# A change to a kernel

A Trainium2 kernel in raw Bass for eight cores. Each change is traced through the code before it is run; then its result is given, and at the end why.

## The inputs

From the reference program:

~~~python
D_MODEL = 2048
BATCH = 2
SEQ = 4096
DEPTH = 4
PLE_DIM = 256
ATTN_WIDTH = D_MODEL // 2
POOL_WIDTH = D_MODEL - ATTN_WIDTH
HEAD_DIM = 64
N_HEADS = ATTN_WIDTH // HEAD_DIM
N_KV_HEADS = max(1, N_HEADS // 8)
KV_GROUP = N_HEADS // N_KV_HEADS
WINDOW = 128
BLOCK = WINDOW
POOL_WINDOWS = (2, 4, 8, 16)
N_POOL_GROUPS = len(POOL_WINDOWS)
POOL_GROUP_DIM = POOL_WIDTH // N_POOL_GROUPS
REL_BUCKETS = 32
REL_MAX_DIST = 128
LN_EPS = 1e-5
DEEPNORM_ALPHA = (2.0 * DEPTH) ** 0.25
DEEPNORM_BETA = (8.0 * DEPTH) ** -0.25
Q_COLS = N_HEADS * HEAD_DIM
KV_COLS = N_KV_HEADS * HEAD_DIM
SPLIT_SIZES = (Q_COLS, KV_COLS, KV_COLS, ATTN_WIDTH, POOL_WIDTH, POOL_WIDTH)
SPLIT_POINTS = tuple(int(c) for c in np.cumsum(SPLIT_SIZES)[:-1])
IN_COLS = int(sum(SPLIT_SIZES))
def setup_inputs(seed: int = 0) -> dict:
    key = jax.random.key(seed)
    ks = jax.random.split(key, 14)
    f32 = jnp.float32
    x = jax.random.normal(ks[0], (BATCH, SEQ, D_MODEL), f32)
    p = jax.random.normal(ks[1], (DEPTH, BATCH, SEQ, PLE_DIM), f32)
    w_in = jax.random.normal(ks[2], (DEPTH, D_MODEL, IN_COLS), f32) * D_MODEL ** -0.5
    b_in = jax.random.normal(ks[3], (DEPTH, IN_COLS), f32) * 0.02
    w_out = jax.random.normal(ks[4], (DEPTH, D_MODEL, D_MODEL), f32) * (D_MODEL ** -0.5 * DEEPNORM_BETA)
    attn_sinks = jax.random.normal(ks[5], (DEPTH, N_HEADS), f32) * 0.5
    rel_bias = jax.random.normal(ks[6], (REL_BUCKETS, N_HEADS), f32) * 0.1
    w_pool = jax.random.normal(ks[7], (DEPTH, N_POOL_GROUPS, POOL_GROUP_DIM, POOL_GROUP_DIM), f32) * POOL_GROUP_DIM ** -0.5
    pool_scale = 1.0 + 0.1 * jax.random.normal(ks[8], (DEPTH, POOL_WIDTH), f32)
    w_ple = jax.random.normal(ks[9], (DEPTH, PLE_DIM, D_MODEL), f32) * PLE_DIM ** -0.5
    w_gate_ple = jax.random.normal(ks[10], (DEPTH, D_MODEL, D_MODEL), f32) * D_MODEL ** -0.5
    ln_gain = 1.0 + 0.02 * jax.random.normal(ks[11], (DEPTH, D_MODEL), f32)
    ln_bias = 0.02 * jax.random.normal(ks[12], (DEPTH, D_MODEL), f32)
    return {"x": x, "p": p, "w_in": w_in, "b_in": b_in, "w_out": w_out,
            "attn_sinks": attn_sinks, "rel_bias": rel_bias, "w_pool": w_pool,
            "pool_scale": pool_scale, "w_ple": w_ple, "w_gate_ple": w_gate_ple,
            "ln_gain": ln_gain, "ln_bias": ln_bias}
~~~

## The kernel

This version passes the check below. Parts that the changes do not touch are left out, as marked.

~~~python
import math
from contextlib import ExitStack
import numpy as np
import concourse.bass as bass
import concourse.mybir as mybir
from concourse.bass_utils import run_bass_kernel_spmd
F32 = mybir.dt.float32
BF16 = mybir.dt.bfloat16
U8 = mybir.dt.uint8
I32 = mybir.dt.int32
AF = mybir.ActivationFunctionType
ALU = mybir.AluOpType
AX = mybir.AxisListType
ESZ = {F32: 4, BF16: 2, U8: 1, I32: 4}
D = 2048
DC = 16
DEPTH = 4
B, S = 2, 4096
NCORES = 8
CHUNK = 1024
HALO = 512
T = CHUNK + HALO
NBLK = T // 128
KEEP = (NBLK - 1) * 128
ALPHA = (2.0 * DEPTH) ** 0.25
LN_EPS = 1e-5
SPLIT = 7
POOL_WINDOWS = (2, 4, 8, 16)
BIG = 1e30
NA = 34
CHUNK_AT = {"k": 0, "v": 1, "q": 2, "ga": 10, "u": 18, "gp": 26}
C_Q, C_K, C_GA, C_U, C_GP, C_PS, C_GAIN, C_BIAS, NCOL = 0, 8, 9, 17, 25, 33, 41, 57, 73
NSLOT = 5
ARENA_BYTES = 211456
class Arena:
    def __init__(self, tensor, size):
        self.t = tensor
        self.size = size
        self.top = 0
    def alloc(self, nbytes):
        off = (self.top + 31) // 32 * 32
        self.top = off + nbytes
        assert self.top <= self.size, ("SBUF arena overflow", self.top, self.size)
        return off
    def view(self, off, shape, dtype):
        n = int(np.prod(shape)) * ESZ[dtype]
        v = self.t[:, off:off + n].bitcast(dtype)
        if len(shape) == 1:
            return v
        names = "abcde"[:len(shape)]
        pat = "p (" + " ".join(names) + ") -> p " + " ".join(names)
        kw = {names[i]: shape[i] for i in range(len(shape) - 1)}
        return v.rearrange(pat, **kw)
    def new(self, shape, dtype):
        n = int(np.prod(shape)) * ESZ[dtype]
        off = self.alloc(n)
        return self.view(off, shape, dtype)
class Signal:
    def __init__(self, nc, stack, name, keys):
        self.sem = stack.enter_context(nc.semaphore(name))
        self.at = {k: i + 1 for i, k in enumerate(keys)}
        self.n = 0
    def __getitem__(self, key):
        return self.sem, self.at[key]
    def up(self, key):
        self.n += 1
        assert self.at[key] == self.n, key
        return self.sem, 1
class Landing:
    def __init__(self, nc, stack, name):
        self.sem = stack.enter_context(nc.semaphore(name))
        self.n = 0
    def up(self):
        self.n += 1
        return self.sem, 16
    def nth(self, n):
        return self.sem, 16 * n
ADD_AT = 3
NROOT = 15
class Slot:
    def __init__(self, kind, idx):
        self.kind, self.idx = kind, idx
        self.map = []
        self.square, self.add, self.part, self.root = [], [], [], []
        self.score, self.turn, self.value = [], [], []
class Pass:
    def __init__(self, l, half):
        self.l, self.half = l, half
        self.b0, self.b1 = (l + 1, SPLIT) if half == "A" else (SPLIT, NBLK)
        self.nb = self.b1 - self.b0
        self.N = 128 * self.nb
        self.hal = 128 if half == "A" else 0
        self.wide = self.hal + self.N
        self.x0 = 128 * (self.b0 - 1)
        self.key0 = 0 if half == "A" else 1
        self.edge = 128 * (4 - self.b0) if half == "A" else None
        self.subs = [(j, i) for j in range(8) for i in range(self.nb)]
        seq = [("k", 0), ("v", 0), ("q", 0)]
        for j in range(8):
            a = "u" if j % 2 == 0 else "gp"
            ab = (j, j + 1) if j % 2 == 0 else (j - 1, j)
            seq += [(a, ab[0]), ("ga", j), ("g", 2 * j), (a, ab[1])]
            seq += [("q", j + 1)] if j < 7 else []
            seq += [("g", 2 * j + 1)]
        self.slots = [Slot(*k) for k in seq]
        last = len(seq) - 1
        for s in self.slots:
            if s.kind == "ga" and s.idx in (1, 3, 5):
                s.map.append(s.idx - 1)
            if s.kind == "q" and s.idx in (2, 4, 6):
                s.map.append(s.idx - 1)
        self.slots[-1].map = [6, 7]
        for d in range(16):
            self.slots[2 + d].square.append(d)
            self.slots[ADD_AT + d].add.append(d)
        for k in range(3):
            self.slots[25 + 4 * k].part.append(k)
            for i in range(4):
                self.slots[25 + 4 * k + i].root += [(k, 4 * i + m) for m in range(4) if 4 * i + m < NROOT]
        self.late = []
        lowest = [3 + max(6 * j - 1, 0) for j, _ in self.subs]
        latest = [last - 1] * len(self.subs)
        for n in reversed(range(len(self.subs) - 1)):
            latest[n] = max(latest[n + 1] - 1, lowest[n])
        at = 2
        for n, low in enumerate(lowest):
            at = min(max(at + 1, low, 3 + n * 45 // (len(self.subs) - 1)), latest[n])
            self.slots[at].score.append(n)
            self.slots[min(at + 2, last)].turn.append(n)
            (self.slots[at + 3].value if at + 3 <= last else self.late).append(n)
def pool_steps(p):
    return [2 + 2 * (pg + 2) + (2 if p.half == "A" else 0) - (0 if p.half == "A" else 1) for pg in range(4)]
def splits(n):
    return [(a, min(a + 512, n)) for a in range(0, n, 512)]
def build_program(n_layers):
    L = n_layers
    assert L == DEPTH
    nc = bass.Bass("TRN2", target_bir_lowering=False)
    def dram(name, shape, kind="ExternalInput"):
        return nc.dram_tensor(name, list(shape), F32, kind=kind).ap()
    xT_d = dram("xT", [DC, 128, T])
    pT_d = dram("pT", [L, 128, 2, T])
    wA_d = dram("wA", [L, NA, 128, 2048])
    wP_d = dram("wP", [L, 4, 128, 512])
    wG_d = dram("wG", [L, DC, 128, 2048])
    wO_d = dram("wO", [L, DC, 128, 2048])
    wE_d = dram("wE", [L, DC, 128, 256])
    cols_d = dram("cols", [128, L * NCOL])
    sink_d = dram("sink", [128, L * 16])
    vbias_d = dram("vbias", [128, L * 128])
# ... lines 151 to 157 left out
    arena_t = stack.enter_context(nc.sbuf_tensor("arena", [128, ARENA_BYTES], U8))
    psum_t = stack.enter_context(nc.psum_tensor("psum", [128, 8, 512], F32))
    A = Arena(arena_t, ARENA_BYTES)
    x_off = A.alloc(DC * KEEP * 4)
    X = A.view(x_off, [DC, KEEP], F32)
    rxh = A.alloc(24576)
    rab = A.alloc(24576)
    ET = A.new([16, 256], BF16)
    KT = A.new([2, 7 * 128], BF16)
    VT = A.new([7, 2, 128], BF16)
    WS = A.new([NSLOT, 2048], BF16)
    Q_off = A.alloc(2 * 1280)
    SC = A.new([2, 2, 257], F32)
    PR = A.new([2, 2, 256], BF16)
    PTT = A.new([2, 2, 256], BF16)
# ... lines 173 to 176 left out
    WE = A.new([2, 256], BF16)
    WP = A.new([512], BF16)
    COLS = A.new([L, NCOL], F32)
    HALF = A.new([L, 24], F32)
    SINK = A.new([L, 8, 2], F32)
    VB = A.new([2, 128], F32)
    FLAG = A.new([8], F32)
    NEGF = A.new([1], F32)
    INVC = A.new([4, 16], F32)
    IDF = A.new([128], F32)
    IDENT = A.new([128], BF16)
    ONEF = A.new([128], F32)
    ONE = A.new([2], BF16)
    NEGM = A.new([2, 2], F32)
    SUM = A.new([2, 2], F32)
    REC = A.new([2, 2], F32)
    UC = A.new([8, 16], F32)
    ST = A.new([16], F32)
    VAR, TMP, RS, MR = (A.new([8], F32) for _ in range(4))
    def ring(s):
        return psum_t[:, 2 * s:2 * s + 2, :].rearrange("p a b -> p (a b)")
    score_bank = psum_t[:, 4, :]
    spare_bank = psum_t[:, 4:6, :].rearrange("p a b -> p (a b)")
    turn_bank = psum_t[:, 6, 0:256].bitcast(BF16).rearrange("p (a b) -> p a b", a=2)
    stat_bank = psum_t[:, 6, :]
    sums_bank = psum_t[:, 5, :].rearrange("p (a b) -> p a b", a=2)
    value_bank = psum_t[:, 7, :]
    passes = [Pass(l, h) for l in range(L) for h in "AB"]
    first, final = passes[0], passes[-1]
    no = {p: i for i, p in enumerate(passes)}
    def prev(p):
        return passes[no[p] - 1] if no[p] else None
    def xh(p, dc, a, b):
        if p is first:
            return A.view(x_off, [DC, KEEP * 2], BF16)[:, dc, KEEP * 2 - p.wide + a:KEEP * 2 - p.wide + b]
        return A.view(rxh, [DC, p.wide], BF16)[:, dc, a:b]
    def ab(p, j):
        return A.view(rab, [DC, p.N], BF16)[:, j, :]
    def big_tile(p, k):
        if p is first:
            return A.view(gt_off + k * 3072 if k < 3 else rxh, [768], F32)
        return A.view(gt_off + k * 2560, [p.N], F32)
    def gate_a(p, j):
        return big_tile(p, j % 2)
    def th_tile(p):
        return big_tile(p, 2)
    def gate_p(p, jb):
        return big_tile(p, 3 if jb < 7 else 0)
    def q_tile(p, j):
        if p is first:
            return A.view(rxh + 3072 + (j % 2) * 1536, [768], BF16)
        return A.view(Q_off + (j % 2) * 1280, [p.N], BF16)
    def u_tile(p):
        return A.view(rxh + 6144 if p is first else u_off, [16 + p.N], F32)
    def t_tile(p, k):
        if p is first:
            return A.view(rxh + 9312 + k * 1600, [400], F32)
        return A.view(t_off + k * 1344, [336], F32)
    def p_tile(p):
        return A.view(rxh + 12544 if p is first else pt_off, [2, p.N], BF16)
    def y_tile(k, dch):
        return A.view(gt_off + k * 2560, [2, final.N], BF16)[:, dch % 2, :]
    def diag_tile(k):
        return A.view(gt_off + 5120 + k * 2560, [final.N], F32)
    def sums(q, k):
        if q is first:
            return A.view((rxh, rab)[k] + 20480, [6, 128], F32)
        if q is final:
            return A.view((gt_off + 5120, rab + 20480)[k], [q.nb, 128], F32)
        return X[:, 5 * k:5 * k + q.nb, 0:128]
    def squares(q, d):
        if q is first:
            return [(0, 4, A.view(rxh + 23552, [4, 128], BF16)), (4, 6, A.view(rab + 23552, [2, 128], BF16))]
        at = 128 * (d % 2)
        return [(0, q.nb, A.view(x_off, [DC, KEEP * 2], BF16)[:, 10:10 + q.nb, at:at + 128])]
    def root_tile(q, k, n):
        if q is first:
            return A.view((rxh, rab)[k] + 23552, [2, 128], F32)[:, 0:n, :]
        return X[:, 10 + 2 * k:10 + 2 * k + n, 0:128]
    def blocks(v):
        return v.rearrange("p (a b) -> p a b", b=128)
    def stat_parts(q):
        return [(a, min(a + 2, q.nb)) for a in range(0, q.nb, 2)]
    def diff_tile(p, j):
        return ab(p, 8 + (j + 2 if j < 6 else j))
    def edge_table(p):
        return A.view(rxh + 20480 if p is first else rab + 23552, [2, 256], BF16)
    def xrow(p, d):
        return X[:, d, p.x0:p.x0 + p.N]
    chunks, through = [], []
    for p in passes:
        for s in p.slots:
            chunks.append((p, s.kind, s.idx))
            through.append((p, s.kind, s.idx))
            if s.kind == "g":
                through.append((p, "e", s.idx))
            through += [(p, "map", jb) for jb in s.map if jb < 7]
        for d in range(DC):
            chunks.append((p, "o", d))
            through.append((p, "o", d))
    through += [(final, "r", 0), (final, "mr", 0)]
    chunk_no = {k: n for n, k in enumerate(chunks)}
    through_no = {k: n for n, k in enumerate(through)}
    def bank(key):
        return ring(through_no[key] % 2) if key in through_no else spare_bank
    def sig(name, keys):
        return Signal(nc, stack, name, list(keys))
    of_subs = [(p, n) for p in passes for n in range(len(p.subs))]
    slots = [(p, s) for p in passes for s in p.slots]
    th_users = [(p, s.kind, s.idx) for p, s in slots if s.kind in ("ga", "gp", "g")]
    th_no = {k: n for n, k in enumerate(th_users)}
    u_order = [(p, s.idx) for p, s in slots if s.kind == "u"]
    rows = [(p, d) for p in passes for d in range(DC)]
    sub_no = {k: i for i, k in enumerate(of_subs)}
    two_heads = [(p, n, hd) for p, n in of_subs for hd in range(2)]
    edges = [(p, n) for p, n in of_subs if p.half == "A" and p.b0 + p.subs[n][1] == 4]
    def normed_at(d):
        return [0, 1] if d == 0 else [d + 1] if d < DC - 1 else []
    def copied_at(q, d):
        if q is first and d in (13, 14):
            return [13, 14] if d == 14 else []
        return normed_at(d - 1) if d else []
    chunk_mm = sig("chunk_mm", chunks)
    ple_mm = sig("ple_mm", rows)
    map_mm = sig("map_mm", [(p, jb) for p in passes for jb in range(8)])
    score_mm = sig("score_mm", of_subs)
    turn_mm = sig("turn_mm", of_subs)
    value_mm = sig("value_mm", of_subs)
    stat_mm = sig("stat_mm", range(DC))
    spread_mm = sig("spread_mm", ("r", "mr"))
    sums_mm = sig("sums_mm", [(p, k) for p in passes[:-1] for k in range(len(stat_parts(p)))])
    k_out = sig("k_out", [(p, hd) for p in passes for hd in range(2)])
    q_out = sig("q_out", [(p, j) for p in passes for j in range(8)])
    u_out = sig("u_out", u_order)
    th_out = sig("th_out", th_users)
    gate_in = sig("gate_in", [k for k in th_users if k[1] != "g"])
    prob_exp = sig("prob_exp", two_heads)
    turn_out = sig("turn_out", of_subs)
    row_sq = sig("row_sq", [(p, d) for p, d in rows if p is not final])
    y_hi = sig("y_hi", range(DC))
    y_sq = sig("y_sq", range(DC))
# ... lines 318 to 320 left out
    table = sig("table", ["et"])
    v_out = sig("v_out", passes)
    carry = sig("carry", [(p, w) for p in passes if p.half == "A" for w in "kv"])
    ple_sum = sig("ple_sum", rows)
    th_done = sig("th_done", th_users)
    pool_step = sig("pool_step", [(p, j, k) for p, j in u_order for k in range(pool_steps(p)[j // 2])])
    b_out = sig("b_out", [(p, jb) for p in passes for jb in range(8)])
    edge_in = sig("edge_in", [(p, n, k) for p, n in edges for k in range(2)])
    score_in = sig("score_in", [(p, n, k) for p, n in of_subs for k in ("sink", 0, 1)])
    prob_rec = sig("prob_rec", of_subs)
    prob_out = sig("prob_out", two_heads)
    a_out = sig("a_out", of_subs)
    y_out = sig("y_out", rows)
    xh_out = sig("xh_out", [(p, d) for p in passes[2:] for d in range(DC)])
    stat_step = sig("stat_step", range(16))
    root_step = sig("root_step", [(p, k, i) for p in passes[:-1] for k in range(len(stat_parts(p))) for i in range(NROOT)])
    row_sum = sig("row_sum", [(p, d, k) for p, d in rows if p is not final for k in range(2)])
    ln_mul = sig("ln_mul", rows)
    ln_sub = sig("ln_sub", rows)
    const_in = Landing(nc, stack, "in_const")
    table_in = Landing(nc, stack, "in_table")
    xh_in = {(p, k): Landing(nc, stack, "in_xh%d_%d" % (no[p], k)) for p in passes[:2] for k in range(8)}
    x_in = {(p, k): Landing(nc, stack, "in_x%d_%d" % (no[p], k)) for p in passes[:2] for k in range(4)}
    w_in = [Landing(nc, stack, "in_w%d" % k) for k in range(NSLOT)]
    we_in = [Landing(nc, stack, "in_we%d" % k) for k in range(2)]
    wp_in = Landing(nc, stack, "in_wp")
    pt_in = Landing(nc, stack, "in_pt")
    vb_in = [Landing(nc, stack, "in_vb%d" % l) for l in range(L)]
    out_done = Landing(nc, stack, "out")
    NCONST = 6
    def last_sub(p):
        return p, len(p.subs) - 1
    def sub_before(p, n, k=1):
        i = sub_no[p, n] - k
        return of_subs[i] if i >= 0 else None
    def pe_program(pe):
        def free_bank(key):
            n = through_no[key]
            if n < 2:
                return
            p, kind, idx = through[n - 2]
            if kind == "k":
                pe.wait_ge(*k_out[p, 1])
            elif kind == "v":
                pe.wait_ge(*v_out[p])
            elif kind == "q":
                pe.wait_ge(*q_out[p, idx])
            elif kind == "u":
                pe.wait_ge(*u_out[p, idx])
            elif kind in ("ga", "gp"):
                pe.wait_ge(*gate_in[p, kind, idx])
            elif kind == "g":
                pe.wait_ge(*th_out[p, kind, idx])
            elif kind == "e":
                pe.wait_ge(*ple_sum[p, idx])
            elif kind == "map":
                pe.wait_ge(*b_out[p, idx])
            elif kind == "o":
                pe.wait_ge(*y_out[p, idx])
            else:
                pe.wait_ge(*spread_out[kind])
        def weights(key):
            n = chunk_no[key]
            pe.wait_ge(*w_in[n % NSLOT].nth(n // NSLOT + 1))
            return WS[:, n % NSLOT, :].rearrange("p (a b) -> p a b", a=DC)
        def wide_chunk(p, key, a, b):
            free_bank(key)
            W = weights(key)
            out = bank(key)
            if key[1] == "k" and no[p] >= 2:
                pe.wait_ge(*xh_out[p, DC - 1])
            for dc in range(DC):
                if key[1] == "k" and no[p] < 2 and dc % 2 == 0:
                    pe.wait_ge(*xh_in[p, dc // 2].nth(1))
                for c, d in splits(b - a):
                    mm = pe.matmul(out[:, c:d], lhsT=W[:, dc, :], rhs=xh(p, dc, a + c, a + d), start=(dc == 0), stop=(dc == DC - 1))
            mm.then_inc(*chunk_mm.up(key))
        def v_chunk(p):
            key = (p, "v", 0)
            free_bank(key)
            W = weights(key)
            out = bank(key)
            for i in range(p.wide // 128):
                for dc in range(DC):
                    mm = pe.matmul(out[:, i * 128:(i + 1) * 128], lhsT=xh(p, dc, i * 128, (i + 1) * 128), rhs=W[:, dc, :],
                                   start=(dc == 0), stop=(dc == DC - 1))
            mm.then_inc(*chunk_mm.up(key))
        def out_chunk(p, d):
            key = (p, "o", d)
            free_bank(key)
            W = weights(key)
            out = bank(key)
            order = [8, 9, 10, 11, 12, 13, 0, 1, 2, 3, 4, 5, 6, 14, 15, 7]
            for k, c in enumerate(order):
                if d == 0:
                    if k == 0:
                        pe.wait_ge(*b_out[p, 5])
                    if c == 14:
                        pe.wait_ge(*b_out[p, 7])
                    if c == 0:
                        pe.wait_ge(*a_out[p, 7 * p.nb - 1])
                    if c == 7:
                        for n in p.late:
                            values(p, n)
                        pe.wait_ge(*a_out[last_sub(p)])
                for a, b in splits(p.N):
                    mm = pe.matmul(out[:, a:b], lhsT=W[:, c, :], rhs=ab(p, c)[:, a:b], start=(k == 0), stop=(k == DC - 1))
            mm.then_inc(*chunk_mm.up(key))
        def ple(p, d):
            key = (p, "e", d)
            if d == 0:
                pe.wait_ge(*pt_in.nth(no[p] + 1))
            n = DC * no[p] + d
            pe.wait_ge(*we_in[n % 2].nth(n // 2 + 1))
            free_bank(key)
            W = WE[:, n % 2, :].rearrange("p (a b) -> p a b", a=2)
            for kc in range(2):
                for a, b in splits(p.N):
                    mm = pe.matmul(bank(key)[:, a:b], lhsT=W[:, kc, :], rhs=p_tile(p)[:, kc, a:b], start=(kc == 0), stop=(kc == 1))
            mm.then_inc(*ple_mm.up((p, d)))
        def pool_map(p, jb):
            pg = jb // 2
            W = WP.rearrange("p (a b) -> p a b", a=2)
            key = (p, "map", jb)
            pe.wait_ge(*wp_in.nth(4 * no[p] + pg + 1))
            pe.wait_ge(*pool_step[p, 2 * pg + 1, pool_steps(p)[pg] - 1])
            if key in through_no:
                free_bank(key)
            else:
                pe.wait_ge(*score_in[last_sub(p) + (1,)])
            for kc in range(2):
                for a, b in splits(p.N):
                    mm = pe.matmul(bank(key)[:, a:b], lhsT=W[:, kc, (jb % 2) * 128:(jb % 2 + 1) * 128], rhs=diff_tile(p, 2 * pg + kc)[:, a:b],
                                   start=(kc == 0), stop=(kc == 1))
            mm.then_inc(*map_mm.up((p, jb)))
        def scores(p, n):
            j, i = p.subs[n]
            if n == 0:
                pe.wait_ge(*k_out[p, 1])
                if p.half == "B":
                    pe.wait_ge(*carry[prev(p), "k"])
            pe.wait_ge(*q_out[p, j])
            if sub_before(p, n) is not None:
                pe.wait_ge(*score_in[sub_before(p, n) + (1,)])
            if n == 0 and no[p]:
                pe.wait_ge(*b_out[prev(p), 7])
            pe.matmul(score_bank, lhsT=q_tile(p, j)[:, i * 128:(i + 1) * 128], rhs=KT[:, :, i * 128:(i + 2) * 128], start=True,
                      stop=True).then_inc(*score_mm.up((p, n)))
        def turns(p, n):
            P = PR[:, sub_no[p, n] % 2]
            pe.wait_ge(*prob_out[p, n, 1])
            if sub_before(p, n) is not None:
                pe.wait_ge(*turn_out[sub_before(p, n)])
            for hd in range(2):
                for kc in range(2):
                    cols = slice(kc * 128, (kc + 1) * 128)
                    mm = pe.transpose(out=turn_bank[:, hd, cols], in_=P[:, hd, cols], identity=IDENT)
            mm.then_inc(*turn_mm.up((p, n)))
        def values(p, n):
            j, i = p.subs[n]
            PT = PTT[:, sub_no[p, n] % 2]
            if n == 0:
                pe.wait_ge(*v_out[p])
                if p.half == "B":
                    pe.wait_ge(*carry[prev(p), "v"])
            pe.wait_ge(*turn_out[p, n])
            if sub_before(p, n) is not None:
                pe.wait_ge(*a_out[sub_before(p, n)])
            for kc in range(2):
                for hd in range(2):
                    mm = pe.matmul(value_bank[:, 0:128], lhsT=VT[:, i + kc, hd, :], rhs=PT[:, hd, kc * 128:(kc + 1) * 128],
                                   start=(kc == 0 and hd == 0), stop=(kc == 1 and hd == 1))
            mm.then_inc(*value_mm.up((p, n)))
        def stats(d):
            pe.wait_ge(*y_sq[d])
            if d == 0:
                pe.wait_ge(*turn_out[last_sub(final)])
            for k in range(2):
                for i in range(final.nb):
                    mm = pe.matmul(stat_bank[:, k * final.nb + i:k * final.nb + i + 1], lhsT=y_tile(k, d)[:, i * 128:(i + 1) * 128],
                                   rhs=ONE[:, 0:1], start=(d == 0 and k == 0 and i == 0), stop=(d == DC - 1), skip_group_check=True)
            mm.then_inc(*stat_mm.up(d))
        def spread(k):
            key = (final, ("r", "mr")[k], 0)
            free_bank(key)
            pe.wait_ge(*stat_step[14 + k])
            for a, b in splits(final.N):
                mm = pe.matmul(bank(key)[:, a:b], lhsT=ONEF, rhs=diag_tile(k)[:, a:b], start=True, stop=True)
            mm.then_inc(*spread_mm.up(key[1]))
        def sum_up(q, k):
            a, b = stat_parts(q)[k]
            if k == 0:
                pe.wait_ge(*row_sum[q, DC - 1, 1])
                pe.wait_ge(*b_out[q, 7])
            else:
                pe.wait_ge(*root_step[q, k - 1, 1])
            for i in range(2):
                mm = pe.matmul(sums_bank[:, i, 0:128 * (b - a)], lhsT=ONEF, rhs=sums(q, i)[:, a:b, :], start=True, stop=True)
            mm.then_inc(*sums_mm.up((q, k)))
        pe.wait_ge(*init["ident"])
        for p in passes:
            q = prev(p)
            for s in p.slots:
                if s.kind == "v":
                    v_chunk(p)
                elif s.kind == "k":
                    wide_chunk(p, (p, "k", 0), 0, p.wide)
                elif s.kind == "u":
                    wide_chunk(p, (p, "u", s.idx), max(p.hal - 16, 0), p.wide)
                else:
                    wide_chunk(p, (p, s.kind, s.idx), p.hal, p.wide)
                for n in s.score:
                    scores(p, n)
                if s.kind == "g":
                    ple(p, s.idx)
                for n in s.turn:
                    turns(p, n)
                for jb in s.map:
                    pool_map(p, jb)
                for n in s.value:
                    values(p, n)
                for k in s.part:
                    if q is not None and k < len(stat_parts(q)):
                        sum_up(q, k)
            for d in range(DC):
                out_chunk(p, d)
                if p is final and d:
                    stats(d - 1)
        stats(DC - 1)
        spread(0)
        spread(1)
    def act_program(act):
        def col(p, k):
            return COLS[:, p.l, k:k + 1]
        def gate(p, kind, idx):
            key = (p, kind, idx)
            n = th_no[key]
            tile = gate_a(p, idx) if kind == "ga" else gate_p(p, idx)
            act.wait_ge(*chunk_mm[key])
            if kind == "ga" and idx > 1:
                act.wait_ge(*a_out[p, (idx - 1) * p.nb - 1])
            if kind == "gp" and 0 < idx < 7:
                act.wait_ge(*b_out[p, idx - 1])
            if kind == "gp" and idx == 7:
                act.wait_ge(*a_out[p, 7 * p.nb - 1])
            act.activation(out=tile, in_=bank(key)[:, 0:p.N], func=AF.Identity,
                           bias=col(p, (C_GA if kind == "ga" else C_GP) + idx)).then_inc(*gate_in.up(key))
            if n:
                act.wait_ge(*th_done[th_users[n - 1]])
            act.wait_ge(*gate_in[key])
            act.activation(out=th_tile(p), in_=tile, func=AF.Tanh, scale=0.5).then_inc(*th_out.up(key))
        def tanh(p, d):
            key = (p, "g", d)
            act.wait_ge(*chunk_mm[key])
            act.wait_ge(*th_done[th_users[th_no[key] - 1]])
            act.activation(out=th_tile(p), in_=bank(key)[:, 0:p.N], func=AF.Tanh, scale=0.5).then_inc(*th_out.up(key))
        def spread(k):
            name = ("r", "mr")[k]
            act.wait_ge(*spread_mm[name])
            act.activation(out=sums(final, 1 - k), in_=blocks(bank((final, name, 0))[:, 0:final.N]), func=AF.Copy).then_inc(*spread_out.up(name))
        def square(q, d):
            bufs = 1 if q is first else 2
            act.wait_ge(*y_out[q, d])
            if d >= bufs:
                act.wait_ge(*row_sum[q, d - bufs, 1])
            for a, b, place in squares(q, d):
                done = act.activation(out=place, in_=blocks(xrow(q, d))[:, a:b, :], func=AF.Square)
            done.then_inc(*row_sq.up((q, d)))
        def ln_final(q, d):
            act.wait_ge(*ln_sub[q, d])
            act.activation(out=xrow(q, d), in_=xrow(q, d), func=AF.Identity, bias=col(q, C_BIAS + d),
                           scale=col(q, C_GAIN + d)).then_inc(*ln_out.up((q, d)))
        act.wait_ge(*const_in.nth(NCONST))
        act.wait_ge(*init["half2"])
        for p in passes:
            q = prev(p)
            for s in p.slots:
                key = (p, s.kind, s.idx)
                if s.kind == "k":
# ... lines 600 to 602 left out
                    elif q is not None:
                        act.wait_ge(*score_mm[last_sub(q)])
                    elif no[p] == 0:
                        act.wait_ge(*init["zero"])
                    for hd in range(2):
                        half = slice(64 * hd, 64 * hd + 64)
                        act.activation(out=KT[half, hd, p.key0 * 128:p.key0 * 128 + p.wide], in_=bank(key)[half, 0:p.wide], func=AF.Identity,
                                       bias=COLS[half, p.l, C_K:C_K + 1]).then_inc(*k_out.up((p, hd)))
                elif s.kind == "q":
                    act.wait_ge(*chunk_mm[key])
                    if s.idx > 1:
                        act.wait_ge(*score_mm[p, (s.idx - 1) * p.nb - 1])
                    act.activation(out=q_tile(p, s.idx), in_=bank(key)[:, 0:p.N], func=AF.Identity,
                                   bias=col(p, C_Q + s.idx)).then_inc(*q_out.up((p, s.idx)))
# ... lines 617 to 627 left out
                for n in s.turn:
                    act.wait_ge(*turn_mm[p, n])
                    if sub_before(p, n, 2) is not None:
                        act.wait_ge(*value_mm[sub_before(p, n, 2)])
                    act.activation(out=PTT[:, sub_no[p, n] % 2], in_=turn_bank, func=AF.Copy).then_inc(*turn_out.up((p, n)))
                for n in s.score:
                    k = sub_no[p, n] % 2
                    act.wait_ge(*score_in[p, n, 1])
                    for hd in range(2):
                        act.activation(out=SC[:, k, hd, :], in_=SC[:, k, hd, :], func=AF.Exp, bias=NEGM[:, k, hd:hd + 1], scale=-1.0,
                                       accum_out=SUM[:, k, hd:hd + 1]).then_inc(*prob_exp.up((p, n, hd)))
                for d in s.square:
                    if q is not None:
# ... lines 641 to 655 left out
    def dve_program(dve):
        def gate(p, kind, idx):
            key = (p, kind, idx)
            tile = gate_a(p, idx) if kind == "ga" else gate_p(p, idx)
            dve.wait_ge(*th_out[key])
            dve.scalar_tensor_tensor(out=tile, in0=th_tile(p), scalar=1.0, in1=tile, op0=ALU.add, op1=ALU.mult).then_inc(*th_done.up(key))
        def residual(p, d):
# ... lines 663 to 669 left out
            if no[p] >= 2:
                dve.wait_ge(*ln_out[passes[no[p] - 2], d])
            dve.wait_ge(*ple_sum[p, d])
            dve.scalar_tensor_tensor(out=xrow(p, d), in0=xrow(p, d), scalar=2.0 * ALPHA, in1=th, op0=ALU.mult,
                                     op1=ALU.add).then_inc(*th_done.up((p, "g", d)))
        def pool_mix(p, jb):
            key = (p, "map", jb)
            dve.wait_ge(*th_done[p, "gp", jb])
            dve.wait_ge(*map_mm[p, max(jb, 7) if jb >= 6 else jb])
            dve.scalar_tensor_tensor(out=ab(p, 8 + jb), in0=bank(key)[:, 0:p.N], scalar=HALF[:, p.l, 16 + jb:17 + jb],
                                     in1=gate_p(p, jb), op0=ALU.mult, op1=ALU.mult).then_inc(*b_out.up((p, jb)))
        def pooling(p, j, h):
            pg = j // 2
# ... lines 683 to 685 left out
            H = p.N // 2
            def up():
                pooled.append(len(pooled))
                return pool_step.up((p, j, pooled[-1]))
            def done():
                return pool_step[p, j, pooled[-1]]
# ... lines 692 to 710 left out
            dve.scalar_tensor_tensor(out=out[:, h * H:(h + 1) * H], in0=src[:, 0:H], scalar=1.0 / w, in1=u[:, base:base + H],
                                     op0=ALU.mult, op1=ALU.subtract).then_inc(*up())
            if p.half == "A" and 0 <= p.edge - h * H < H:
                c = p.edge - h * H
                fix = t_tile(p, (pg + 1) % 2)[:, 0:16]
# ... lines 716 to 719 left out
        def score_sum(p, n):
            j, i = p.subs[n]
            k = sub_no[p, n] % 2
            pair = ET[:, 2 * j:2 * j + 2, :]
            if (p, n) in edges:
                table_ = edge_table(p)
                dve.wait_ge(*score_in[sub_before(p, n) + (1,)])
                dve.tensor_scalar(out=table_[:, :, 0:128], in0=pair[:, :, 0:128], scalar1=NEGF[:, 0:1], scalar2=None,
                                  op0=ALU.add).then_inc(*edge_in.up((p, n, 0)))
                dve.tensor_copy(out=table_[:, :, 128:256], in_=pair[:, :, 128:256]).then_inc(*edge_in.up((p, n, 1)))
                dve.wait_ge(*edge_in[p, n, 1])
                pair = table_
            if sub_before(p, n, 2) is not None:
                dve.wait_ge(*prob_out[sub_before(p, n, 2) + (1,)])
            dve.tensor_copy(out=SC[:, k, :, 256], in_=SINK[:, p.l, j, :]).then_inc(*score_in.up((p, n, "sink")))
            dve.wait_ge(*score_mm[p, n])
            for hd in range(2):
                dve.tensor_tensor_reduce(out=SC[:, k, hd, 0:256], in0=score_bank[:, hd * 256:hd * 256 + 256], in1=pair[:, hd, :], scale=-0.125,
                                         scalar=SINK[:, p.l, j, hd:hd + 1], op0=ALU.add, op1=ALU.min,
                                         accum_out=NEGM[:, k, hd:hd + 1]).then_inc(*score_in.up((p, n, hd)))
        def score_norm(p, n):
            k = sub_no[p, n] % 2
            dve.wait_ge(*prob_exp[p, n, 1])
            dve.reciprocal(out=REC[:, k, :], in_=SUM[:, k, :]).then_inc(*prob_rec.up((p, n)))
            dve.wait_ge(*prob_rec[p, n])
            if sub_before(p, n, 2) is not None:
                dve.wait_ge(*turn_mm[sub_before(p, n, 2)])
            for hd in range(2):
                dve.tensor_scalar(out=PR[:, k, hd, :], in0=SC[:, k, hd, 0:256], scalar1=REC[:, k, hd:hd + 1], scalar2=None,
                                  op0=ALU.mult).then_inc(*prob_out.up((p, n, hd)))
        def attended(p, n):
            j, i = p.subs[n]
            cols = slice(i * 128, (i + 1) * 128)
            dve.wait_ge(*value_mm[p, n])
            dve.wait_ge(*th_done[p, "ga", j])
            dve.scalar_tensor_tensor(out=ab(p, j)[:, cols], in0=value_bank[:, 0:128], scalar=0.5, in1=gate_a(p, j)[:, cols],
                                     op0=ALU.mult, op1=ALU.mult).then_inc(*a_out.up((p, n)))
        def statistics():
            nb = final.nb
            def up(k):
                return stat_step.up(k)
            def need(k):
                dve.wait_ge(*stat_step[k])
            mean, var, r, tmp, mr = ST[:, 0:nb], VAR[:, 0:nb], RS[:, 0:nb], TMP[:, 0:nb], MR[:, 0:nb]
            dve.wait_ge(*stat_mm[DC - 1])
            dve.tensor_scalar(out=ST[:, 0:2 * nb], in0=stat_bank[:, 0:2 * nb], scalar1=1.0 / D, scalar2=None, op0=ALU.mult).then_inc(*up(0))
            need(0)
            dve.tensor_tensor(out=tmp, in0=mean, in1=mean, op=ALU.mult).then_inc(*up(1))
            need(1)
            dve.scalar_tensor_tensor(out=var, in0=ST[:, nb:2 * nb], scalar=4.0 * LN_EPS, in1=tmp, op0=ALU.add, op1=ALU.subtract).then_inc(*up(2))
            need(2)
            dve.tensor_scalar(out=r.bitcast(I32), in0=var.bitcast(I32), scalar1=-0.5, scalar2=float(0x5f3759df), op0=ALU.mult,
                              op1=ALU.add).then_inc(*up(3))
            for k in range(3):
                need(3 + 3 * k)
                dve.tensor_tensor(out=tmp, in0=r, in1=r, op=ALU.mult).then_inc(*up(4 + 3 * k))
                need(4 + 3 * k)
                dve.scalar_tensor_tensor(out=tmp, in0=tmp, scalar=-0.5, in1=var, op0=ALU.mult, op1=ALU.mult).then_inc(*up(5 + 3 * k))
                need(5 + 3 * k)
                dve.scalar_tensor_tensor(out=r, in0=tmp, scalar=1.5, in1=r, op0=ALU.add, op1=ALU.mult).then_inc(*up(6 + 3 * k))
            need(12)
            dve.tensor_tensor(out=mr, in0=mean, in1=r, op=ALU.mult).then_inc(*up(13))
        def diagonals():
            nb = final.nb
            dve.wait_ge(*stat_step[13])
            for k, v in enumerate((RS[:, 0:nb], MR[:, 0:nb])):
                dve.tensor_tensor(out=blocks(diag_tile(k)), in0=IDF.unsqueeze(1).broadcast_to([128, nb, 128]),
                                  in1=v.unsqueeze(2).broadcast_to([128, nb, 128]), op=ALU.mult).then_inc(*stat_step.up(14 + k))
        def root(q, k, i):
            a, b = stat_parts(q)[k]
            mean, var = sums(q, 0)[:, a:b, :], sums(q, 1)[:, a:b, :]
            r, tmp = root_tile(q, 0, b - a), root_tile(q, 1, b - a)
# ... lines 792 to 795 left out
            else:
                dve.wait_ge(*root_step[q, k, i - 1])
                if i == 1:
                    done = dve.tensor_scalar(out=var, in0=two, scalar1=1.0 / D, scalar2=4.0 * LN_EPS, op0=ALU.mult, op1=ALU.add)
# ... lines 800 to 812 left out
                else:
                    done = dve.scalar_tensor_tensor(out=var if i == 13 else r, in0=tmp, scalar=1.5, in1=r, op0=ALU.add, op1=ALU.mult)
            done.then_inc(*root_step.up((q, k, i)))
        def add_row(q, d):
            dve.wait_ge(*y_out[q, DC - 1])
# ... lines 818 to 830 left out
        def normalise(q, ds):
            k = len(stat_parts(q)) - 1
            for d in ds:
                dve.wait_ge(*(spread_out["r"] if q is final else root_step[q, k, 13]))
                dve.tensor_tensor(out=blocks(xrow(q, d)), in0=blocks(xrow(q, d)), in1=sums(q, 1)[:, 0:q.nb, :],
                                  op=ALU.mult).then_inc(*ln_mul.up((q, d)))
            for d in ds:
                dve.wait_ge(*(spread_out["mr"] if q is final else root_step[q, k, 14]))
                dve.wait_ge(*ln_mul[q, d])
                dve.tensor_tensor(out=blocks(xrow(q, d)), in0=blocks(xrow(q, d)), in1=sums(q, 0)[:, 0:q.nb, :],
                                  op=ALU.subtract).then_inc(*ln_sub.up((q, d)))
# ... lines 842 to 850 left out
        dve.memset(KT.rearrange("p a b -> p (a b)"), 0.0).then_inc(*init.up("zerok"))
        dve.memset(VT.rearrange("p a b c -> p (a b c)"), 0.0).then_inc(*init.up("zero"))
        dve.wait_ge(*init["zero"])
        pooled = []
        for p in passes:
            q = prev(p)
            scored, half_done = [], None
            for s in p.slots:
# ... lines 859 to 863 left out
                if s.kind == "v":
                    dve.wait_ge(*chunk_mm[p, "v", 0])
                    if q is not None:
                        dve.wait_ge(*value_mm[last_sub(q)])
                    nv = p.wide // 128
                    if p.l >= 2 and p.half == "A":
# ... lines 870 to 904 left out
            if p.half == "A":
                dve.wait_ge(*score_mm[last_sub(p)])
                dve.tensor_copy(out=KT[:, :, 0:128], in_=KT[:, :, p.N:p.N + 128]).then_inc(*carry.up((p, "k")))
                dve.wait_ge(*value_mm[last_sub(p)])
                dve.tensor_copy(out=VT[:, 0, :, :], in_=VT[:, p.nb, :, :]).then_inc(*carry.up((p, "v")))
            nx = passes[no[p] + 1] if 1 <= no[p] < len(passes) - 1 else None
            def next_copy(k):
                a = nx.x0 - nx.hal
                dve.wait_ge(*ln_out[q, k])
                if q is first and k >= 13:
                    dve.wait_ge(*ln_sub[q, DC - 1])
                dve.tensor_copy(out=xh(nx, k, 0, nx.wide), in_=X[:, k, a:a + nx.wide]).then_inc(*xh_out.up((nx, k)))
# ... lines 917 to 930 left out
    def pool_program(pool):
        def load(key):
            p, kind, idx = key
            n = chunk_no[key]
            if n >= NSLOT:
                pool.wait_ge(*chunk_mm[chunks[n - NSLOT]])
            src = wG_d[p.l, idx] if kind == "g" else wO_d[p.l, idx] if kind == "o" else wA_d[p.l, CHUNK_AT[kind] + idx]
            pool.dma_start(out=WS[:, n % NSLOT, :], in_=src).then_inc(*w_in[n % NSLOT].up())
        def x_copy(p, k):
            for_two = xT_d[2 * k:2 * k + 2, :, (p.b0 * 128 - p.hal):p.b1 * 128].rearrange("a p t -> p a t")
            if p is first:
                dst = A.view(x_off, [DC, KEEP * 2], BF16)[:, 2 * k:2 * k + 2, KEEP * 2 - p.wide:]
            else:
                dst = A.view(rxh, [DC, p.wide], BF16)[:, 2 * k:2 * k + 2, :]
            pool.dma_start(out=dst, in_=for_two).then_inc(*xh_in[p, k].up())
        for p in passes:
            for s in p.slots:
                key = (p, s.kind, s.idx)
                if s.kind == "g":
                    if s.idx == 0:
                        if p is not first:
                            pool.wait_ge(*ple_mm[prev(p), DC - 1])
                        pool.dma_start(out=p_tile(p), in_=pT_d[p.l][:, :, p.b0 * 128:p.b1 * 128]).then_inc(*pt_in.up())
                    n = DC * no[p] + s.idx
# ... lines 955 to 957 left out
                if s.kind == "gp" and s.idx % 2 == 1:
                    n = 4 * no[p] + s.idx // 2
                    if n:
                        pool.wait_ge(*map_mm[passes[(n - 1) // 4], 2 * ((n - 1) % 4) + 1])
                    pool.dma_start(out=WP, in_=wP_d[p.l, s.idx // 2]).then_inc(*wp_in.up())
                load(key)
# ... lines 964 to 969 left out
            for d in range(DC):
                load((p, "o", d))
                if p is first and d == 4:
                    pool.wait_ge(*ple_mm[p, DC - 1])
                    pool.wait_ge(*b_out[p, 7])
                    pool.wait_ge(*score_mm[last_sub(p)])
                if p is first and 4 <= d < 12:
                    x_copy(passes[1], d - 4)
    def sp_program(sp):
# ... lines 979 to 992 left out
        for l in range(2, L):
            sp.wait_ge(*v_out[passes[2 * l - 3]])
            sp.dma_start(out=VB[:, l % 2, :], in_=vbias_d[:, l * 128:(l + 1) * 128]).then_inc(*vb_in[l].up())
        for p in passes[-2:]:
# ... lines 997 to 1009 left out
def _t5_bucket(dist):
    max_exact = 16
    d = np.maximum(dist, 0)
    d_f = np.maximum(d, 1).astype(np.float64)
    large = max_exact + (np.log(d_f / max_exact) / math.log(128 / max_exact) * (32 - max_exact)).astype(np.int64)
    large = np.minimum(large, 31)
    return np.where(d < max_exact, d, large)
# ... lines 1017 to 1029 left out
def _pair_cols(j):
    return np.concatenate([64 * j + np.arange(64), 512 + 64 * j + np.arange(64)])
def _layer_weights(inp, l):
    w_in = np.asarray(inp["w_in"][l], np.float32)
    b_in = np.asarray(inp["b_in"][l], np.float32)
    def chunk(cols):
        w = w_in[:, cols]
        return w.reshape(DC, 128, 128).transpose(1, 0, 2).reshape(128, 2048)
# ... lines 1038 to 1042 left out
    cols = np.empty((128, NCOL), np.float32)
    for kind, lists in where.items():
# ... lines 1045 to 1057 left out
    wP = wp.reshape(4, 2, 128, 256).transpose(0, 2, 1, 3).reshape(4, 128, 512)
    def ochunks(w, kc):
        r = w.reshape(kc, 128, DC, 128).transpose(2, 1, 0, 3)
        return np.ascontiguousarray(r).reshape(DC, 128, kc * 128)
    order = np.concatenate([_pair_cols(j) for j in range(8)] + [np.arange(1024, 2048)])
# ... lines 1063 to 1068 left out
_PROG_CACHE = {}
def _get_prog(n_layers):
    if n_layers not in _PROG_CACHE:
        _PROG_CACHE[n_layers] = build_program(n_layers)
    return _PROG_CACHE[n_layers]
def _run_layers(x_full, inp, layers):
# ... lines 1075 to 1086 left out
    cols = np.ascontiguousarray(np.concatenate([w[5] for w in lw], axis=1))
    sink = np.tile(np.concatenate([w[6] for w in lw])[None], (128, 1)).astype(np.float32)
    vbias = np.tile(np.concatenate([w[7] for w in lw])[None], (128, 1)).astype(np.float32)
    p_all = np.asarray(inp["p"], np.float32)
    in_maps = []
    for c in range(NCORES):
# ... lines 1093 to 1104 left out
        in_maps.append({
# ... lines 1106 to 1109 left out
            "invc": np.tile((inv_head if first else inv_std).reshape(1, 64), (128, 1)).astype(np.float32),
# ... lines 1111 to 1119 left out
def kernel(**inputs):
    x = np.asarray(inputs["x"], np.float32)
    return _run_layers(x, inputs, list(range(DEPTH)))
~~~

## The check

Each version is built for the chip and then run in the instruction-level simulator with its race detector on. The run must end, and the outputs must be finite and agree with the reference within bounds. A version can fail by a data race, a semaphore race, a deadlock, NaN or inf, wrong values, a read of memory that it has not written, or a refusal by the build. The simulator fills memory that was never written with NaN and refuses most reads of bytes that still belong to an earlier tile. The race detector takes semaphore waits and drains, with what follows from them, as order. Queue order serves between TensorE's matmuls and transposes, except in the row-tile case below; on another engine it does not order a compute instruction's write after an earlier compute instruction's read, whatever the distance. It also counts as data races, when nothing orders them, two engines on one PSUM bank and 32-partition quadrant, reads included; two matmuls from different row tiles of one tiling mode into one bank and quadrant; and two Pool instructions in which different Q7 cores both read or both write the same 16 partitions, the cores being counted from each operand's start partition. A wait on an engine's compute instruction covers its earlier compute instructions. Most reads of SBUF or PSUM bytes last written under another tensor's name are refused, padding included.

## Change 1, to the kernel above

~~~diff
--- before.py
+++ after.py
@@ -196,11 +196,11 @@
     def ring(s):
         return psum_t[:, 2 * s:2 * s + 2, :].rearrange("p a b -> p (a b)")
     score_bank = psum_t[:, 4, :]
-    spare_bank = psum_t[:, 4:6, :].rearrange("p a b -> p (a b)")
-    turn_bank = psum_t[:, 6, 0:256].bitcast(BF16).rearrange("p (a b) -> p a b", a=2)
+    map_bank = psum_t[:, 5:7, :].rearrange("p a b -> p (a b)")
+    turn_bank = psum_t[:, 7, 0:256].bitcast(BF16).rearrange("p (a b) -> p a b", a=2)
     stat_bank = psum_t[:, 6, :]
     sums_bank = psum_t[:, 5, :].rearrange("p (a b) -> p a b", a=2)
-    value_bank = psum_t[:, 7, :]
+    value_bank = psum_t[:, 7, 256:384]
     passes = [Pass(l, h) for l in range(L) for h in "AB"]
     first, final = passes[0], passes[-1]
     no = {p: i for i, p in enumerate(passes)}
@@ -270,7 +270,6 @@
             through.append((p, s.kind, s.idx))
             if s.kind == "g":
                 through.append((p, "e", s.idx))
-            through += [(p, "map", jb) for jb in s.map if jb < 7]
         for d in range(DC):
             chunks.append((p, "o", d))
             through.append((p, "o", d))
@@ -278,7 +277,7 @@
     chunk_no = {k: n for n, k in enumerate(chunks)}
     through_no = {k: n for n, k in enumerate(through)}
     def bank(key):
-        return ring(through_no[key] % 2) if key in through_no else spare_bank
+        return ring(through_no[key] % 2) if key in through_no else map_bank
     def sig(name, keys):
         return Signal(nc, stack, name, list(keys))
     of_subs = [(p, n) for p in passes for n in range(len(p.subs))]
@@ -348,6 +347,9 @@
     vb_in = [Landing(nc, stack, "in_vb%d" % l) for l in range(L)]
     out_done = Landing(nc, stack, "out")
     NCONST = 6
+    def sums_before(p, jb):
+        order = [x for s in p.slots for x in [("map", jb) for jb in s.map] + [("sum", k) for k in s.part]]
+        return [k for kind, k in order[:order.index(("map", jb))] if kind == "sum" and k < len(stat_parts(prev(p)))][-1:]
     def last_sub(p):
         return p, len(p.subs) - 1
     def sub_before(p, n, k=1):
@@ -373,8 +375,6 @@
                 pe.wait_ge(*th_out[p, kind, idx])
             elif kind == "e":
                 pe.wait_ge(*ple_sum[p, idx])
-            elif kind == "map":
-                pe.wait_ge(*b_out[p, idx])
             elif kind == "o":
                 pe.wait_ge(*y_out[p, idx])
             else:
@@ -444,10 +444,13 @@
             key = (p, "map", jb)
             pe.wait_ge(*wp_in.nth(4 * no[p] + pg + 1))
             pe.wait_ge(*pool_step[p, 2 * pg + 1, pool_steps(p)[pg] - 1])
-            if key in through_no:
-                free_bank(key)
-            else:
-                pe.wait_ge(*score_in[last_sub(p) + (1,)])
+            if jb:
+                pe.wait_ge(*b_out[p, jb - 1])
+            elif no[p]:
+                pe.wait_ge(*b_out[prev(p), 7])
+            if prev(p) is not None:
+                for k in sums_before(p, jb):
+                    pe.wait_ge(*root_step[prev(p), k, 1])
             for kc in range(2):
                 for a, b in splits(p.N):
                     mm = pe.matmul(bank(key)[:, a:b], lhsT=W[:, kc, (jb % 2) * 128:(jb % 2 + 1) * 128], rhs=diff_tile(p, 2 * pg + kc)[:, a:b],
@@ -488,7 +491,7 @@
                 pe.wait_ge(*a_out[sub_before(p, n)])
             for kc in range(2):
                 for hd in range(2):
-                    mm = pe.matmul(value_bank[:, 0:128], lhsT=VT[:, i + kc, hd, :], rhs=PT[:, hd, kc * 128:(kc + 1) * 128],
+                    mm = pe.matmul(value_bank, lhsT=VT[:, i + kc, hd, :], rhs=PT[:, hd, kc * 128:(kc + 1) * 128],
                                    start=(kc == 0 and hd == 0), stop=(kc == 1 and hd == 1))
             mm.then_inc(*value_mm.up((p, n)))
         def stats(d):
@@ -509,10 +512,11 @@
             mm.then_inc(*spread_mm.up(key[1]))
         def sum_up(q, k):
             a, b = stat_parts(q)[k]
+            p = passes[no[q] + 1]
             if k == 0:
                 pe.wait_ge(*row_sum[q, DC - 1, 1])
-                pe.wait_ge(*b_out[q, 7])
-            else:
+            pe.wait_ge(*b_out[p, max(jb for jb in range(6) if k not in sums_before(p, jb))])
+            if k:
                 pe.wait_ge(*root_step[q, k - 1, 1])
             for i in range(2):
                 mm = pe.matmul(sums_bank[:, i, 0:128 * (b - a)], lhsT=ONEF, rhs=sums(q, i)[:, a:b, :], start=True, stop=True)
@@ -752,7 +756,7 @@
             cols = slice(i * 128, (i + 1) * 128)
             dve.wait_ge(*value_mm[p, n])
             dve.wait_ge(*th_done[p, "ga", j])
-            dve.scalar_tensor_tensor(out=ab(p, j)[:, cols], in0=value_bank[:, 0:128], scalar=0.5, in1=gate_a(p, j)[:, cols],
+            dve.scalar_tensor_tensor(out=ab(p, j)[:, cols], in0=value_bank, scalar=0.5, in1=gate_a(p, j)[:, cols],
                                      op0=ALU.mult, op1=ALU.mult).then_inc(*a_out.up((p, n)))
         def statistics():
             nb = final.nb
~~~

### Trace

1. The diff, hunk by hunk.
 - Bank views: `spare_bank` (banks 4-5) becomes `map_bank` (banks 5-6). `turn_bank` moves from bank 6 to bank 7, columns 0:256. `value_bank` becomes bank 7, columns 256:384. `stat_bank` (6) and `sums_bank` (5) stay.
 - `through` loses its map entries, and `bank` sends every map to `map_bank`.
 - New `sums_before(p, jb)`.
 - `free_bank` loses its map branch.
 - `pool_map` waits on the previous `b_out` and on `root_step` of an earlier sum, in place of `free_bank` or the last `score_in`.
 - `values` and `attended` use the narrower `value_bank`.
 - `sum_up` waits on a computed `b_out[p, ...]` for each k, in place of `b_out[q, 7]` at k = 0.

2. Shapes. `turn_bank` is 256 fp32 columns seen as 512 bf16, split 2 x 256, and fills bytes 0-1023 of bank 7. `value_bank` is 128 fp32 columns at bytes 1024-1535. `map_bank` holds 1024 fp32 columns against a largest N of 768, and `splits` cuts at 512, so no matmul crosses a bank. The operands are legal and no bytes overlap.

3. Accumulation bits in bank 7. Does a transpose spoil a value group? `values` issues its four matmuls in a row, with `start` on the first only, and no transpose stands between them. Finished data survives a later clearing of the bits. This closes.

4. Ring parity. Without map entries the banks simply alternate along `through`. `free_bank` takes `through[n - 2]`, whose kinds are k, v, q, u, ga, gp, g, e, o, r and mr; each kind that can be met has a branch. A spread finds `o` entries two places back. Nothing is lost here.

5. The schedule for pass 0. nb = 6 gives 48 sub-blocks and 50 slots, so `last` = 49. With the caps in `latest`, `at` is 3, 3, 4, 5, 6, 7, 8, 8 for n = 0 to 7. Slot 5 holds turns 0 and 1. Slot 6 holds turn 2, then values 0 and 1. Slot 7 holds turn 3, then value 2. From there the usual slot has turn n+1 followed by value n.

6. Bank 7 now has three users: TensorE in `turns` and `values`, ScalarE reading `turn_bank`, and VectorE reading `value_bank`. All use all four quadrants. The Trainium skill's PSUM page counts any two engines on one bank and quadrant as a collision, disjoint columns and two reads included. Are the pairs ordered?

7. First pair: ScalarE's copy for n+1 against the matmuls of `values(n)`. In slot 7, `turns(3)` ends with `turn_mm`. ScalarE then waits on `turn_mm[p, 3]` and `value_mm[sub_before(p, n, 2)]`, which is value 1, and reads bank 7. TensorE goes straight on to `values(2)`, which waits on `turn_out[p, 2]` and `a_out` of 1. Neither names `turn_out` 3, and the copy does not wait on `value_mm` 2.

8. Could an indirect wait close it? Only if `a_out` 1 came after a VectorE wait on something ScalarE issued behind copy 3. `attended` itself waits on `value_mm[p, n]` and `th_done[p, "ga", j]`. Its place in the VectorE loop is in left-out lines. Value 1 is issued in slot 6 and copy 3 in slot 7, so an `attended(1)` made with its own slot's values precedes any slot 7 wait. No printed line supplies the order.

9. Second pair: VectorE's `attended(n)` against ScalarE's copy n+1, two reads of bank 7. `attended(2)` follows `value_mm` 2, while copy 3 needs only `value_mm` 1. Again no printed wait orders them. In the old layout these were banks 7 and 6, which is why the passing code carried no such wait. The suspicion stands, in pass 0.

10. Map bank against sums. Slots: `ga` 1 at 10 has map 0, `q` 2 at 13 map 1, `ga` 3 at 22 map 2, `q` 4 at 25 map 3, `ga` 5 at 34 map 4, `q` 6 at 37 map 5, and slot 49 maps 6 and 7. Sums 0, 1 and 2 are at 25, 29 and 33, and in slot 25 map 3 precedes sum 0.

11. `sums_before` ends in `[-1:]`. In pass 1, q is the first pass with nb = 6, hence three parts. Maps 0 to 3 give []; maps 4 and 5 give [2]. Thus `pool_map(4)` waits on `root_step[q, 2, 1]`, which is right.

12. `sum_up(q, 0)` takes `max(jb for jb in range(6) if k not in sums_before(p, jb))`. For k = 0, 0 is not in [2], so jb = 4 and 5 qualify and the maximum is 5. Only k = 2 gets the evidently meant 3.

13. So in slot 25 of pass 1 TensorE waits for `b_out[p, 5]`, value 8 + 6 = 14. That increment needs `map_mm[p, 5]`, and `pool_map(p, 5)` is behind the wait on the same TensorE queue, in slot 37. Nothing else raises `b_out`. This is a hang on every schedule, provided the run reaches pass 1.

14. Remaining places. `stats` writes bank 6 at the end; TensorE has by then waited on `b_out[p, 7]` in `out_chunk` at d = 0, so the map readers are done. `map_bank` no longer touches bank 4, so dropping the last `score_in` wait is sound. Map jb after map jb-1 is closed by `b_out[p, jb - 1]`, and map 0 by `b_out[prev(p), 7]`. `pool_mix` for jb 6 waits on `map_mm` 7, but `pool_map(7)` now waits on `b_out[p, 6]`, which `pool_mix(6)` raises after that wait: TensorE waits for `b_out` 6 and VectorE waits for `map_mm` 7. That is a second circular wait, and it already stands at slot 49 of pass 0.

15. Weighing. Two hangs are certain from printed lines: maps 6 and 7 at the end of pass 0, and sum 0 in pass 1. The bank 7 conflict comes earlier, from about slot 7 of pass 0, over forty slots before either hang. Only an unseen VectorE order could close it, and step 8 shows that the natural order does not. With the race detector on during the run, the bank conflict should be met first. The forecast is a data race on bank 7 between ScalarE's transpose read and TensorE's value matmuls or VectorE's value read, with deadlock the close alternative.

Verdict before the run: it fails with a data race (chance of passing: 2 in 100).

### Result

The version failed with a data race.

~~~text
PsumBankConflict: PSUM bank conflict (core 0): DVE READ(psum) and the earlier Activation READ(psum) both use PSUM bank 7, partitions 0-31, and nothing orders them: the earlier instruction is Activation instruction #19 and engine DVE is only synchronized with Activation instructions through #17.
Prior Instruction I-22575 : ACT Activation out=[dt.bfloat16@arena_set+91920:[[105728, 128], [1, 512]]] in=[dt.bfloat16@psum_set+7168:[[8192, 128], [1, 512]], 0, 1, 0] func=ActivationFunctionType.Copy  update:S[turn_out]++1
Current Instruction I-26633 : DVE TensorScalarPtr out=[dt.bfloat16@arena_set+57344:[[105728, 128], [1, 128]]] in=[dt.float32@psum_set+3840:[[4096, 128], [1, 128]], 0.5, dt.float32@arena_set+46472:[[52864, 128], [1, 128]]] op0=AluOpType.mult reverse0=False op1=AluOpType.mult reverse1=False apply_transpose=False is_tensor_scalar_addr=False is_scalar_tensor_tensor=True is_tensor_tensor_scan=False negate_second_output=False  update:S[a_out]++1
~~~

## Trying a fix

Step 9's pair: DVE's `value_bank` read for `a_out` (psum +3840) against Activation #19's `turn_bank` copy (+7168), both bank 7, DVE synchronized through #17. TensorE must alternate turns and values behind `turn_out` and `a_out`. Steps 12 to 14's circular waits (`[-1:]`, map 7 behind `b_out` 6) need mending too.

~~~diff
--- before.py
+++ after.py
@@ -271,4 +271,5 @@
             if s.kind == "g":
                 through.append((p, "e", s.idx))
+            through += [(p, "map", jb) for jb in s.map if jb == 7]
         for d in range(DC):
             chunks.append((p, "o", d))
@@ -350,5 +351,5 @@
     def sums_before(p, jb):
         order = [x for s in p.slots for x in [("map", jb) for jb in s.map] + [("sum", k) for k in s.part]]
-        return [k for kind, k in order[:order.index(("map", jb))] if kind == "sum" and k < len(stat_parts(prev(p)))][-1:]
+        return [k for kind, k in order[:order.index(("map", jb))] if kind == "sum" and k < len(stat_parts(prev(p)))]
     def last_sub(p):
         return p, len(p.subs) - 1
@@ -357,4 +358,5 @@
         return of_subs[i] if i >= 0 else None
     def pe_program(pe):
+        turned, valued = [], []
         def free_bank(key):
             n = through_no[key]
@@ -376,4 +378,6 @@
             elif kind == "e":
                 pe.wait_ge(*ple_sum[p, idx])
+            elif kind == "map":
+                pe.wait_ge(*b_out[p, idx])
             elif kind == "o":
                 pe.wait_ge(*y_out[p, idx])
@@ -445,5 +449,7 @@
             pe.wait_ge(*wp_in.nth(4 * no[p] + pg + 1))
             pe.wait_ge(*pool_step[p, 2 * pg + 1, pool_steps(p)[pg] - 1])
-            if jb:
+            if jb == 7:
+                free_bank(key)
+            elif jb:
                 pe.wait_ge(*b_out[p, jb - 1])
             elif no[p]:
@@ -473,4 +479,6 @@
             P = PR[:, sub_no[p, n] % 2]
             pe.wait_ge(*prob_out[p, n, 1])
+            if valued:
+                pe.wait_ge(*a_out[valued[-1]])
             if sub_before(p, n) is not None:
                 pe.wait_ge(*turn_out[sub_before(p, n)])
@@ -480,4 +488,5 @@
                     mm = pe.transpose(out=turn_bank[:, hd, cols], in_=P[:, hd, cols], identity=IDENT)
             mm.then_inc(*turn_mm.up((p, n)))
+            turned.append((p, n))
         def values(p, n):
             j, i = p.subs[n]
@@ -487,5 +496,5 @@
                 if p.half == "B":
                     pe.wait_ge(*carry[prev(p), "v"])
-            pe.wait_ge(*turn_out[p, n])
+            pe.wait_ge(*turn_out[turned[-1]])
             if sub_before(p, n) is not None:
                 pe.wait_ge(*a_out[sub_before(p, n)])
@@ -495,4 +504,5 @@
                                    start=(kc == 0 and hd == 0), stop=(kc == 1 and hd == 1))
             mm.then_inc(*value_mm.up((p, n)))
+            valued.append((p, n))
         def stats(d):
             pe.wait_ge(*y_sq[d])
@@ -539,9 +549,12 @@
                     ple(p, s.idx)
                 for n in s.turn:
-                    turns(p, n)
+                    if n - 2 not in s.value:
+                        turns(p, n)
                 for jb in s.map:
                     pool_map(p, jb)
                 for n in s.value:
                     values(p, n)
+                    if n + 2 in s.turn:
+                        turns(p, n + 2)
                 for k in s.part:
                     if q is not None and k < len(stat_parts(q)):
~~~

Each turn follows the last value read, and each value follows the last turn copy, so bank 7 is ordered. Value n-2 precedes turn n, as the copy's `value_mm` wait needs. Map 7 takes a ring entry, and the full `sums_before` list makes every sum wait for `b_out` 3. The new risk is deadlock: unseen VectorE lines may run `root` before `pool_mix(3)` in slot 25, or delay `th_done` past `attended`. A pass is likelier than not. Chance of passing: 66 in 100.

The patched version passed the check.

The run confirms the bank 7 order and shows no deadlock; the patched version was not run on a chip. The forecast's fear over `root` and `th_done` was a guess at left-out VectorE lines, and it did not come true. The patch cures the fault. It gives up the overlap of a turn copy with value matmuls and reads, and it puts map 7 into the ring. The map and sum edits were not tested alone.

## Why change 1 failed

The decisive rule is in the Trainium skill's PSUM page: two engines that use one bank and quadrant at the same time collide, disjoint columns and two reads included. Before the change, separate banks for `turn_bank` and `value_bank` kept these reads apart, so no wait was needed.

On a chip it would do harm: the page measures colliding ScalarE and VectorE reads raising the error and returning mostly wrong data; this kernel was not run there.

The trace in hindsight. The forecast was right. Step 9 decided it: VectorE's value read against ScalarE's copy. The result settles the doubt of steps 8 and 9, which rested on the left-out VectorE loop.

Step 5, "3, 3, 4, 5, 6, 7, 8, 8", is false: n = 7 gets 9, since `latest[7]` is 9. Step 15, "from about slot 7", is one slot late: values 0 already follows turn 2 in slot 6. Copy 2 waits for `value_mm` 0 but not for `attended(0)`, so these two reads are unordered, at distance n+2. They are the pair in the message: its output at arena element 57344 is `ab(p, 0)` from column 0, and Activation #19 of pass 0 is copy 2. Step 4's list of kinds is too long: `r` and `mr` are the last two entries of `through`, so `through[n - 2]` is never one of them.

Steps 13 and 14 found two hangs, both of which recount correctly (`b_out` 14; `b_out` 6 against `map_mm` 7) and were not run by themselves. The patched version has neither: without `[-1:]` the maximum in `sum_up` is 3, and map 7 waits through `free_bank` in place of `b_out` 6.

To carry over. When a change packs two PSUM buffers with different engine users into one bank, list every pair of accesses by different engines to one quadrant of that bank, reads included, and find what orders each, directly or through other waits, since waits written for separate banks need not order them.
